# A change to a kernel

A Trainium2 kernel in raw Bass. Each change is traced through the code before it is run; then its result is given, and at the end why.

## The inputs

From the reference program:

~~~python
D_MODEL = 1024
BATCH = 1
SEQ = 512
DEPTH = 1
DEC_BATCH = 8
DEC_SEQ = 4
PAST_LEN = 2048
PAGE_SIZE = 128
SSM_WIDTH = D_MODEL // 2
SSM_GROUP = 16
SSM_GROUPS = SSM_WIDTH // SSM_GROUP
SSM_STATE = 64
NSA_HEADS = 8
HEAD_DIM = 64
NSA_WIDTH = NSA_HEADS * HEAD_DIM
NSA_KV = 2
NSA_REP = NSA_HEADS // NSA_KV
KV_WIDTH = NSA_KV * HEAD_DIM
BLK = 64
N_SEL = 16
WINDOW = 512
Q_CHUNK = 64
ROT_DIM = HEAD_DIM // 4
ROPE_THETA = 500000.0
MEM_LEN = 256
X_HEADS = 4
X_HEAD_DIM = 128
X_WIDTH = X_HEADS * X_HEAD_DIM
D_FF = 4 * D_MODEL
N_IN = SSM_WIDTH + NSA_WIDTH + 6 * KV_WIDTH + 3 * NSA_HEADS + 2 * D_MODEL
EPS = 1e-6
NEG_INF = -1e30
FORCE_SCORE = 1e4
F32 = jnp.float32
kernel_name = 'hybrid_s5_nsa_decode_step'
~~~

The reference program's inputs, by name, type and shape:

~~~text
x_prompt: float32 [1, 512, 1024]
x_sample: float32 [8, 4, 1024]
cache_nsa_kv: float32 [1, 160, 128, 4, 2, 64]
cache_win_kv: float32 [1, 8, 512, 2, 2, 64]
state_ssm: float32 [1, 8, 32, 64, 2]
cache_mem_kv: float32 [1, 8, 256, 2, 4, 128]
page_table: int32 [8, 16]
mem_prompt: float32 [1, 256, 1024]
g_mix_pre: float32 [1, 1024]
w_in: float32 [1, 1024, 3864]
ssm_lam_re: float32 [1, 32, 64]
ssm_lam_im: float32 [1, 32, 64]
ssm_log_dt: float32 [1, 32]
ssm_b_re: float32 [1, 32, 64, 16]
ssm_b_im: float32 [1, 32, 64, 16]
ssm_c_re: float32 [1, 32, 16, 64]
ssm_c_im: float32 [1, 32, 16, 64]
ssm_d: float32 [1, 512]
w_glu: float32 [1, 512, 512]
b_glu: float32 [1, 512]
cmp_pe_k: float32 [1, 64, 64]
w_cmpk1: float32 [1, 4096, 64]
w_cmpk2: float32 [1, 64, 64]
cmp_pe_v: float32 [1, 64, 64]
w_cmpv1: float32 [1, 4096, 64]
w_cmpv2: float32 [1, 64, 64]
w_br_ssm: float32 [1, 512, 1024]
w_br_nsa: float32 [1, 512, 1024]
w_out: float32 [1, 1024, 1024]
g_mix_post: float32 [1, 1024]
g_x_pre: float32 [1, 1024]
g_mem: float32 [1, 1024]
w_xq: float32 [1, 1024, 512]
w_xk: float32 [1, 1024, 512]
w_xv: float32 [1, 1024, 512]
w_xo: float32 [1, 512, 1024]
g_x_post: float32 [1, 1024]
g_mlp_pre: float32 [1, 1024]
w_up: float32 [1, 1024, 4096]
w_down: float32 [1, 4096, 1024]
g_mlp_post: float32 [1, 1024]
~~~

## The kernel

This version passes the check below. Parts that the changes do not touch are left out, as marked.

~~~python
import math
from contextlib import ExitStack
import numpy as np
import concourse.bass as bass
from concourse import mybir
F32 = mybir.dt.float32
F32R = mybir.dt.float32r
I32 = mybir.dt.int32
ALU = mybir.AluOpType
ACT = mybir.ActivationFunctionType
AX = mybir.AxisListType
P = 128
D = 1024
KD = D // P
TP, DB, DQ = 512, 8, 4
TS = DB * DQ
TOK = TP + TS
HALF = TOK // 2
NT = 5
# ... lines 20 to 23 left out
GP = G_SSM // 2
L = 8
NCH = TP // L
UROWS = NCH + 2 * DB
YROWS = NCH + DB
# ... lines 29 to 31 left out
WIN = 512
WT = WIN // P
# ... lines 34 to 44 left out
for _name, _n in (("ident", P), ("cos", NT * 8), ("sin", NT * 8), ("causal", P), ("cadd", 4 * 8), ("cmul", 4 * 8),
                  ("newadd", NG2 * TS), ("winadd", DQ), ("rows4", P), ("spread", NG2 * P), ("hmask", NH),
# ... lines 47 to 49 left out
CW = _w
def constants():
    c = np.zeros((P, CW), np.float32)
# ... lines 53 to 57 left out
    put("ident", np.eye(P))
# ... lines 59 to 61 left out
    pos[:, 4] = PAST + p % DQ
# ... lines 63 to 74 left out
    new = np.full((P, NG2, DB, DQ), NEG)
    for gg in range(NG2):
        for j in range(DQ):
# ... lines 78 to 80 left out
    put("winadd", np.where(np.arange(DQ)[None, :] > i[:, None], 0.0, NEG))
    put("rows4", (p[:, None] // 4) == (p[None, :] // 4))
    sp = np.zeros((TS, NG2, P))
    for gg in range(NG2):
        sp[(gg * 4 + b) * DQ + i, gg, p] = 1.0
# ... lines 86 to 90 left out
def hybrid_decoder_layer(nc, A, O):
    (y_prompt, y_sample, kv_prompt, kv_sample, win_prompt, win_sample, ssm_prompt, ssm_sample, mem_kv_prompt) = O
# ... lines 93 to 96 left out
    with ctx:
        sems = {}
        def sem(name):
            if name not in sems:
                sems[name] = ctx.enter_context(nc.semaphore(name))
            return sems[name]
# ... lines 103 to 108 left out
        page_ids = ctx.enter_context(nc.sbuf_tensor("page_ids", [1, DB * PAGES], I32))
# ... lines 110 to 119 left out
        consts = place(CW)
# ... lines 121 to 133 left out
        vc = place(DB * P).rearrange("p (b c) -> p b c", b=DB)
# ... lines 135 to 141 left out
        def C(name):
            o, n = _C[name]
            return consts[:, o:o + n]
        ident = C("ident")
# ... lines 146 to 150 left out
        psum = ctx.enter_context(nc.psum_tensor("banks", [P, 8, 512], F32))
        def bank(b, cols=512, at=0, rows=P):
            return psum[0:rows, b, at:at + cols]
        x_a = place(NT * D, R + 13312).rearrange("p (t c) -> p t c", t=NT)
# ... lines 155 to 158 left out
        eps = sm(1)
        ssq = sm(16)
        rms = sm(16)
# ... lines 162 to 178 left out
        c_in = place(512, R + 7680).rearrange("p (z g c) -> p z g c", z=2, g=GP)
# ... lines 180 to 195 left out
        h0raw = sm(256)
        hfp = sm(2 * GP).rearrange("p (z g) -> p z g", z=2)
        hfs = sm(2 * DB * GP).rearrange("p (z b g) -> p z b g", z=2, b=DB)
# ... lines 199 to 215 left out
        def cmp_arrived(cu):
            return sum(n * PAGES // 2 for c, (_, _, n) in enumerate(cmp_units[:cu + 1]) if c % 2 == cu % 2)
# ... lines 218 to 243 left out
        s_sel = place(PAST + TS, R + 5176)
        s_win = place(WIN + TS, R + 7256)
# ... lines 246 to 249 left out
        qbd = place(256, R + 25920).rearrange("p (b c) -> p b c", b=DB)
# ... lines 251 to 274 left out
        qz = place(DB * XH * 32, att0 + 7168).rearrange("p (b h c) -> p b h c", b=DB, h=XH)
# ... lines 276 to 348 left out
        index = {name: i for i, (name, _) in enumerate(chunks)}
        arrived, _n = [], [0] * RING
        for i, (_, parts) in enumerate(chunks):
# ... lines 352 to 397 left out
        def sample_head(h):
            b0 = pair_bank(("SO", 0))
            return psum[:, b0:b0 + 2, h * P:(h + 1) * P].rearrange("p s (j r) -> p s j r", r=32)[:, :, :, h * DQ:(h + 1) * DQ]
# ... lines 401 to 403 left out
        n_out = [0]
        STEPS = 4 * 4 * 4
        DN0 = index[("down", 0)] - SP0
        def h_tiles(t):
            p = (t % 16 * 2 + 4) % 32
            return hid0[:, p:p + 2, :]
        def store(eng, dst, src):
            eng.dma_start(dst, src).then_inc(outs_done, 16)
            n_out[0] += 16
        CMP1_AT = [7 + 8 * cu for cu in range(CU)]
        CMP2_AT = [at + 3 for at in CMP1_AT]
        assert CMP2_AT[-1] < 64
# ... lines 416 to 425 stand in the diff
            "scalar":
                "dt_ready sines pc_exp spT_out",
            "gpsimd":
                "x_zeroed mhalf_set eps_set zrow_set U_zeroed w1_zeroed qbd_zeroed qz_zeroed",
        }
        step_of = {n: (f"{e}_steps_done", i + 1) for e, names in once.items() for i, n in enumerate(names.split())}
        signalled = {}
        def step(name):
            return sem(step_of[name][0]), step_of[name][1]
        def signal(ins, name, n=1):
            if name in step_of:
                s, at = step_of[name]
                assert signalled.get(s, 0) == at - 1, (name, signalled)
                signalled[s] = at
                ins.then_inc(sem(s), 1)
            else:
                ins.then_inc(sem(name), n)
# ... lines 443 to 451 left out
        def tile_rows(t):
            return P if t < 4 else TS
# ... lines 454 to 458 left out
        def cmp_pages(eng, cu, half):
# ... lines 460 to 465 left out
            with eng.Fori(0, n * PAGES // 16) as n8:
                pages = page_numbers(eng, n8 * 8 + (s0 * PAGES + at))
                for i, page in enumerate(pages):
                    eng.dma_start(ck[cu][:, bass.ds(n8 * 8 + (at + i), 1), :],
                                  A["cache_nsa_kv"][0][bass.ds(page, 1), :, v].rearrange("n p g d -> p n (g d)"))\
                        .then_inc(sem(f"cmp_pages_{cu % 2}_{half}"), 16)
# ... lines 472 to 480 left out
                        eng.dma_start(kv_pg[:, b, kc * 4 + i:kc * 4 + i + 1, :],
                                      A["cache_nsa_kv"][0][bass.ds(page, 1), :, 2:4].rearrange("n p z g d -> p n (z g d)"))\
                            .then_inc(sem(f"kv_in_{kc}"), 16)
        block = ctx.enter_context(nc.Block())
        @block.sync
        def _(sp):
            nxt = [0]
            def weights(n=1):
                for _ in range(n):
                    i = nxt[0]
                    nxt[0] += 1
                    if i >= RING:
# ... lines 493 to 508 stand in the diff
            sp.dma_start(lamrow[0:GP, 2, 0:2], A["ssm_log_dt"][0].rearrange("(g m) -> g m", m=2))\
                .then_inc(sem("lam_in"), 16)
            for z, n in enumerate(("ssm_b_re", "ssm_b_im")):
                v = A[n][0].rearrange("(g m) s c -> m s g c", m=2)
                for m in range(2):
                    sp.dma_start(b_in[m * 64:m * 64 + 64, z], v[m]).then_inc(sem("bc_in"), 16)
            for z, n in enumerate(("ssm_c_re", "ssm_c_im")):
                v = A[n][0].rearrange("(a g m) c s -> a g c m s", a=2, m=2)
                for a in range(2):
                    for g in range(8):
                        sp.dma_start(c_raw[g * 16:g * 16 + 16, z, a, :].rearrange("c (m s) -> c m s", m=2), v[a, g])\
                            .then_inc(sem("bc_in"), 16)
            sp.dma_start(drow[:, :], A["ssm_d"][0].partition_broadcast(P)).then_inc(sem("bc_in"), 16)
            sp.dma_start(h0raw[:, :], A["state_ssm"][0].rearrange("b (g m) s z -> (b g) (m s z)", m=2))\
# ... lines 523 to 528 left out
            weights(9)
            store_gate(6)
            store_gate(7)
            weights(1)
            store_gate(8)
            store_gate(9)
            weights(1)
            store_gate(10)
            store_gate(11)
            weights(1)
            sp.wait_ge(sem("pages_in"), 16)
            cache = A["cache_nsa_kv"][0]
            for cu in range(CU):
# ... lines 542 to 552 left out
                if cu == 1:
                    weights(1)
                if cu % 3 == 0:
                    pe = A[("cmp_pe_k", "cmp_pe_v")[cu // 3]][0]
                    for h in range(2):
                        for g in range(2):
                            sp.dma_start(ck[cu][h * 64:h * 64 + 64, NP0 + 4, g * 64:g * 64 + 64], pe)\
                                .then_inc(sem("pe_in"), 16)
                if cu == 0:
                    for v2, name in enumerate(("w_cmpk2", "w_cmpv2")):
                        for h in range(2):
                            sp.dma_start(w2[h * 64:h * 64 + 64, v2, :], A[name][0]).then_inc(sem("w2_in"), 16)
            win = A["cache_win_kv"][0]
            for gg in range(NG2):
# ... lines 567 to 577 stand in the diff
            sp.wait_ge(sem("nsa_s_out"), NG2)
            for j in range(2):
                sp.wait_ge(sem(f"gates_out_{j}"), 16 * 3)
            for m in EARLY:
                sp.dma_start(g0_tiles[m] if m < 8 else g1[:, m - 8], gate_dram[(m - 6) * P:(m - 5) * P, :])\
                    .then_inc(sem("gates_in"), 16)
            sp.dma_start(gP[:, :], A["g_mix_post"][0].partition_broadcast(P)).then_inc(sem("gP_in"), 16)
            sp.dma_start(gX[:, :], A["g_x_pre"][0].partition_broadcast(P)).then_inc(sem("gX_in"), 16)
            weights(index[("outA", 3)] - nxt[0])
            def keys(b):
                if b >= 3:
                    sp.wait_ge(sem("kxs_T"), b - 2)
                sp.dma_start(kslots[b % 3], A["cache_mem_kv"][0, b, :, 0].rearrange("(t p) h d -> p t (h d)", p=P))\
# ... lines 591 to 594 left out
            sp.dma_start(x[0:TS, 4, :], A["x_sample"].rearrange("b q c -> (b q) c")).then_inc(sem("x2_in"), 16)
            for b in range(3):
                keys(b)
            weights(index[("xoA", 1)] - nxt[0])
            for b in range(3, 5):
                keys(b)
            weights(2)
            for b in range(5, DB):
                keys(b)
            sp.wait_ge(sem("late_mm"), late_at[("SS", 1)] + 1)
            for b in range(DB):
                if b == 4:
                    sp.wait_ge(sem("kxs_T"), DB)
# ... lines 608 to 612 left out
            sp.dma_start(gX[:, :], A["g_mlp_pre"][0].partition_broadcast(P)).then_inc(sem("gX_in"), 16)
            weights(index[("down", 6)] - nxt[0])
            sp.wait_ge(sem("late_mm"), len(late))
            sp.dma_start(gb2[:, :], A["g_mlp_post"][0].partition_broadcast(P)).then_inc(sem("gb2_in"), 16)
            weights(len(chunks) - nxt[0])
            sp.wait_ge(sem("y_done"), NT)
            sp.dma_start(y_prompt[0].rearrange("(t p) c -> p t c", p=P), x[:, 0:4, :]).then_inc(sem("y_stored"), 16)
            sp.dma_start(y_sample.rearrange("b q c -> (b q) c"), x[0:TS, 4, :]).then_inc(sem("y_stored"), 16)
            sp.wait_ge(sem("y_stored"), 32)
        @block.gpsimd
        def _(pool):
            signal(pool.memset(x_a[:, 4, :], 0.0), "x_zeroed")
            signal(pool.memset(mhalf, -0.5), "mhalf_set")
# ... lines 626 to 639 stand in the diff
                             (win_prompt[0, 0].rearrange("(t p) z g d -> p t (z g d)", p=P), kvt[:, 0:4, 512:768])):
                pool.dma_start(dst, src).then_inc(sem("kv_stored"), 16)
            for_b = win_sample[0].rearrange("b n z g d -> b n (z g d)")
            pool.dma_start(for_b[:, WIN - DQ:WIN, :], kvt[0:TS, 4, 512:768]).then_inc(sem("kv_stored"), 16)
            pool.wait_ge(*step("q_read"))
            signal(pool.memset(U[64:UROWS], 0.0), "U_zeroed")
            pool.wait_ge(*step("U_zeroed"))
            pool.wait_ge(sem("us_out"), 32)
            us_s = us_dram[TP:TOK].rearrange("(b q) c -> b q c", q=DQ)
            pool.dma_start(U[0:NCH], us_dram[0:TP].rearrange("(n j) c -> n j c", j=L)).then_inc(sem("U_in"), 16)
            pool.dma_start(U[NCH:NCH + DB, 0:DQ], us_s).then_inc(sem("U_in"), 16)
            pool.dma_start(U[NCH + DB:UROWS, DQ:L], us_s).then_inc(sem("U_in"), 16)
# ... lines 652 to 657 left out
            store(pool, ssm_prompt[0, 0].rearrange("(g m) s z -> g (m s z)", m=2), hout[0:GP, 0:256])
            store(pool, ssm_sample[0].rearrange("b (g m) s z -> (b g) (m s z)", m=2), hout[:, 256:512])
# ... lines 660 to 672 left out
            def inverse_rms(n):
                for _ in range(n):
                    e = rms_n[0]
                    rms_n[0] += 1
                    n_rows = TS if squares[e][1] == 4 else P
# ... lines 678 to 698 left out
        def _(pe):
# ... lines 700 to 713 left out
            def chunk(name, k, n):
                i = index[name]
                pe.wait_ge(w_sem[i % RING], arrived[i])
                return slot(i, k, n)
            def prenorm_T(tag, tiles, b0=4):
                for t in tiles:
                    pe.wait_ge(sem("tokens_normed"), normed[tag] + t + 1)
                    if t >= 2:
                        pe.wait_ge(sem("xT_out"), normed[tag] + t - 1)
                    n = tile_rows(t) if tag != "mem" else P
                    src = memn if tag != "mix" else xn
                    for k in range(KD):
# ... lines 726 to 732 stand in the diff
            pe.wait_ge(*step("gains_ready"))
            pe.wait_ge(sem("xT_out"), NT)
            def back(m):
                M = 24 if m == 14 else P
                pe.wait_ge(sem("lin_out"), done_unit(("in", m)))
                if m >= 2:
                    pe.wait_ge(sem("tok_ready"), m - 1)
                f = fT[:, m % 2]
                for t in range(NT):
                    n = tile_rows(t)
                    ins = pe.transpose(bank(4 + 2 * (m % 2) + t // 4, M, (t % 4) * P, rows=n),
                                       f[0:M, tok0(t):tok0(t) + n], ident[0:M, 0:M])
                signal(ins, "back_T")
            def gates(ms):
                for m in ms:
                    c = chunk(("gate", m // 2), KD, 256)
                    linear(("gate", m), lambda k: c[:, k, (m % 2) * P:(m % 2) * P + P], actT, KD)
            for m in range(15):
                c = chunk(("in", m // 2), KD, 256 if m < 14 else 24)
                if m == 14:
# ... lines 753 to 777 stand in the diff
            for n in range(8):
                if n == 0:
                    pe.wait_ge(*step("bp_ready"))
                if n >= 2:
                    pe.wait_ge(sem("m1_out"), n - 1)
                for i in range(4):
                    q = n * 4 + i
                    ins = pe.transpose(bank(4 + n % 2, P, i * P), BP[:, q // GP, q % GP], ident)
                signal(ins, "m1_T")
            for g in range(GP):
                for z in range(2):
                    ins = mm(bank(6, 32, g * 32), BP[:, z, g], cblk[:, z, g], start=(z == 0), stop=(z == 1))
            signal(ins, "lags_mm")
            pe.wait_ge(*step("roped"))
# ... lines 792 to 794 left out
            for i, s in enumerate(srcs):
                if i >= 2:
                    pe.wait_ge(sem("qk_out"), i - 1)
                for t in range(4):
                    pe.transpose(bank(4 + i % 2, P, t * P), s[:, t, :], ident)
                ins = pe.transpose(bank(7, TS, i * TS), s[0:TS, 4, :], ident[0:TS, 0:TS])
# ... lines 801 to 805 left out
            for n in range(6):
                if n >= 2:
                    pe.wait_ge(sem("ut_out"), n - 1)
                for g in range(n * 6, min(n * 6 + 6, G_SSM)):
                    ins = pe.transpose(bank(6 + n % 2, UROWS, (g - n * 6) * UROWS),
                                       U2[g // 16][0:UROWS, g % 16, :], ident[0:UROWS, 0:UROWS])
# ... lines 812 to 819 left out
            signal(ins, "z_mm")
# ... lines 821 to 837 left out
            for z in range(2):
                pe.transpose(bank(4, P, z * P, rows=GP), hfp[:, z], ident)
                ins = pe.transpose(bank(4, P, 256 + z * P), hfs[:, z], ident)
            signal(ins, "hfin_T")
            pe.wait_ge(sem("y_out"), 8)
            pe.wait_ge(*step("ssm_states"))
            for n in range(8):
# ... lines 845 to 847 left out
                for j in range(4):
                    i = half * 4 + j
                    ins = pe.transpose(bank(4 + n % 2, YROWS, j * YROWS), y_sb[0:YROWS, L - 1 - i, ct * P:(ct + 1) * P],
                                       ident[0:YROWS, 0:YROWS])
# ... lines 852 to 856 left out
            def cmp1(cu):
                (v, s0, ns), first = cmp_units[cu], cu % 3 == 0
                pe.wait_ge(sem("w1_in"), 64 * (v + 1))
                for half in range(2):
                    pe.wait_ge(sem(f"cmp_pages_{cu % 2}_{half}"), 16 * cmp_arrived(cu))
# ... lines 862 to 894 left out
            for i in range(N + 3):
# ... lines 896 to 902 left out
                if 2 <= i < N + 2:
# ... lines 904 to 908 left out
                    for kt in range(qt + 1):
                        ins = pe.transpose(bank(2 + j % 2, P, kt * P), p_sb[:, j % 2, kt * P:(kt + 1) * P], ident)
# ... lines 911 to 933 left out
            signal(ins, "sc_done")
            pe.wait_ge(*step("pc_ready"))
            for n in range(8):
                if n >= 2:
                    pe.wait_ge(sem("pcT_out"), n - 1)
                for i in range(4):
                    h = n * 4 + i
                    ins = pe.transpose(bank(2 + n % 2, P, i * P, rows=8), pc_s[:, h * 8:h * 8 + 8], ident)
# ... lines 942 to 949 left out
            for qt in range(4):
# ... lines 951 to 953 left out
                for r in range(REP):
                    ins = pe.transpose(bank(6 + qt % 2, P, r * P), o_acc[:, qt, r * P:(r + 1) * P], ident)
                signal(ins, "o_T")
            pe.wait_ge(sem("nsa_out"), 4)
            for gg in range(NG2):
                if gg:
                    pe.wait_ge(sem("nsa_s_out"), gg)
                signal(mm(bank(6, 24), C("spread")[0:TS, gg * P:(gg + 1) * P], gtk[0:TS, 4, :], start=True, stop=True),
# ... lines 962 to 969 left out
                for u in range(5 + 1):
                    if u < 5:
                        kc = KC_ORDER[u]
                        for b in range(4):
# ... lines 974 to 980 left out
                            for i in range(4):
                                ins = pe.transpose(bank(KT_BANKS[b], P, i * P), kv_pg[:, b, kc % 4 * 4 + i, 0:P], ident)
# ... lines 983 to 1000 left out
                signal(pe.transpose(bank(7, P, 64, rows=32), pcs, ident), "pcs_T")
                for n in range(6):
# ... lines 1003 to 1010 left out
                    if n < 4:
                        for i in range(4):
                            ins = pe.transpose(bank(b_, P, i * P), s_sel[:, (n * 4 + i) * P:(n * 4 + i + 1) * P], ident)
                    elif n == 4:
                        pe.transpose(bank(b_, P, 0, rows=TS), s_sel[:, PAST:PAST + TS], ident)
                        ins = pe.transpose(bank(b_, P, P, rows=TS), s_win[:, WIN:WIN + TS], ident)
                    else:
                        for i in range(4):
                            ins = pe.transpose(bank(b_, P, i * P), s_win[:, i * P:(i + 1) * P], ident)
# ... lines 1020 to 1027 left out
                for b in range(4):
                    pv(b, pT_sel[0:TS, 16], kvt[0:TS, 4, 384:512])
                for b in range(4):
                    pv(b, pT_win[0:TS, 4], kvt[0:TS, 4, 640:768])
# ... lines 1032 to 1040 left out
                signal(pe.transpose(bank(7, P, 384), so_sb, ident), "so_T")
# ... lines 1042 to 1057 left out
            for h in range(XH):
                for t in range(2):
                    ins = pe.transpose(bank(6 + h // 2, P, (h % 2) * 256 + t * P), kx[:, t, h * P:(h + 1) * P], ident)
# ... lines 1061 to 1120 left out
            def post_T(i, t):
# ... lines 1122 to 1127 left out
                for k in range(KD):
                    ins = pe.transpose(bank(b + k // 4, P, (k % 4) * P, rows=n), yT[:, k, tok0(t):tok0(t) + n], ident)
                signal(ins, "post_T")
            def pre_T(t):
# ... lines 1132 to 1137 left out
                for k in range(KD):
                    ins = pe.transpose(bank(2 + k // 4, n, (k % 4) * P), nrm[0:n, q % 2, k * P:(k + 1) * P], ident[0:n, 0:n])
                signal(ins, "pre_T")
            def keys_T(b):
                pe.wait_ge(sem(f"k_win_{b % 3}"), 16 * NG2 + 16 * (b // 3 + 1))
                b0 = pair(("K", b), sem("kxsT_out"), b + 1)
                for h in range(XH):
                    for m in range(2):
                        ins = pe.transpose(bank(b0 + h // 2, P, (h % 2) * 256 + m * P), kslots[b % 3][:, m, h * P:(h + 1) * P], ident)
# ... lines 1147 to 1159 left out
                b0 = pair(("S", t), sem("px_exp"), 4 * i + 4)
# ... lines 1161 to 1164 left out
            def probs_T(t):
# ... lines 1166 to 1168 left out
                for h in range(XH):
                    for m in range(2):
                        ins = pe.transpose(bank(2 + h // 2, P, (h % 2) * 256 + m * P), px[:, i % 2, h, m * P:(m + 1) * P], ident)
# ... lines 1172 to 1235 left out
            for i in range(4):
                ins = pe.transpose(bank(b0, P, i * P), ss[:, i // 2, (i % 2) * P:(i % 2) * P + P], ident)
# ... lines 1238 to 1249 left out
            for i in range(8):
                ins = pe.transpose(bank(b0 + i // 4, P, (i % 4) * P), o_s[:, i // 4, (i % 4) * P:(i % 4) * P + P], ident)
# ... lines 1252 to 1301 left out
                                         stop=(t % 16 == 15 and i == 1 and z == 2))
                signal(ins, "down_mm")
            pe.wait_ge(sem("down_out"), 16)
            for t in range(NT):
                if t >= 2:
                    pe.wait_ge(sem("y_done"), t - 1)
                n = tile_rows(t)
                for k in range(KD):
                    ins = pe.transpose(bank(4 + 2 * (t % 2) + k // 4, P, (k % 4) * P, rows=n), y2T[:, k, tok0(t):tok0(t) + n], ident)
                signal(ins, "y2_T")
        @block.scalar
        def _(act):
# ... lines 1314 to 1319 stand in the diff
                own.wait()
                signal(fn(rms[:, t:t + 1], ssq[:, t:t + 1], ACT.Sqrt, bias=eps, scale=1.0 / D), "rms_mix")
            lr = lamrow
            act.wait_ge(sem("lam_in"), 48)
            signal(fn(lr[0:GP, 2, 0:2], lr[0:GP, 2, 0:2], ACT.Exp), "dt_ready")
            def take(name, f, M=P):
                u = unit[name]
                act.wait_ge(sem("lin_done"), u + 1)
                for h in range(2):
                    signal(f(h, bank(2 * (u % 2) + h, HALF, rows=M), slice(h * HALF, (h + 1) * HALF)), "lin_out")
            for m in range(15):
                if m == 1:
                    act.wait_ge(*step("half_angles"))
                    own(fn(lr[0:GP, 10, :], lr[0:GP, 8, :], ACT.Sin))
                    signal(fn(lr[0:GP, 11, :], lr[0:GP, 9, :], ACT.Sin), "sines")
                if m >= 2:
                    act.wait_ge(sem("back_T"), m - 1)
                if m < 14:
                    take(("in", m), lambda h, ps, s: fn(fT[:, m % 2, s], ps, ACT.Copy))
                else:
                    take(("in", m), lambda h, ps, s: fn(fT[0:24, m % 2, s], ps, ACT.Sigmoid), 24)
            def early_gate(m):
                if m - 6 >= 2:
                    act.wait_ge(sem(f"gates_out_{m % 2}"), 16 * ((m - 6) // 2))
                take(("gate", m), lambda h, ps, s: fn(stage[m % 2][:, s], ps, ACT.Sigmoid))
# ... lines 1345 to 1348 left out
            for a in range(2):
                signal(fn(U2[a][0:UROWS].rearrange("p g (j c) -> p g j c", c=C_SSM),
# ... lines 1351 to 1353 left out
            for n in range(8):
# ... lines 1355 to 1359 left out
                if half == 0:
                    own(fn(yg[:, ct, TP:TOK].rearrange("p (b i) -> p i b", i=DQ), ps[:, :, NCH:YROWS], ACT.Gelu_apprx_tanh))
                signal(fn(yg[:, ct, 0:TP].rearrange("p (n i) -> p i n", i=L)[:, half * 4:half * 4 + 4, :],
                          ps[:, :, 0:NCH], ACT.Gelu_apprx_tanh), "yT_out")
            for m in range(4):
                take(("glu", m), lambda h, ps, s: fn(sg[:, m, s], ps, ACT.Sigmoid, bias=bglu[:, m:m + 1]))
            def cmp_gelu(cu):
                (v, s0, ns), first = cmp_units[cu], cu % 3 == 0
                act.wait_ge(sem("cmp_done"), cu + 1)
                if first:
                    own(fn(cbias[:, v:v + 1], bank(6, 1, 2 * (NP0 + 4)), ACT.Copy))
# ... lines 1371 to 1374 left out
                for h in range(2):
                    rows = slice(h * 64, h * 64 + 64)
                    ins = fn(hz[rows, cu % 2, :, 0:n, h].rearrange("p g n -> p n g"),
# ... lines 1378 to 1383 left out
            for i in range(64):
# ... lines 1385 to 1389 left out
                signal(fn(p_sb[:, i % 2, 0:n], bank(S_BANKS[i % 3], n), ACT.Exp, bias=nmx[:, i:i + 1],
# ... lines 1391 to 1394 left out
            signal(fn(pc_e, pc_s, ACT.Exp), "pc_exp")
            for gg in range(NG2):
                act.wait_ge(sem("pcs_max"), gg + 1)
                signal(fn(pcs, bank(7, 32), ACT.Exp, bias=sst[:, 0:1], accum_out=sst[:, 1:2]), "pcs_exp")
                for u in range(20):
# ... lines 1400 to 1402 left out
                    signal(fn(keys_page(b, kc), bank(KT_BANKS[b]).rearrange("p (n k) -> p n k", n=4), ACT.Copy), "kt_out")
                act.wait_ge(sem("sel_max"), gg + 1)
                signal(fn(s_sel, s_sel, ACT.Exp, bias=sst[:, 2:3], accum_out=sst[:, 3:4]), "sel_exp")
                signal(fn(s_win, s_win, ACT.Exp, bias=sst[:, 4:5], accum_out=sst[:, 5:6]), "sel_exp")
# ... lines 1407 to 1410 left out
                for m in (range(5) if gg == 0 else (5,)):
                    take(("gate", m), lambda h, ps, s: fn(g0_tiles[m][:, s], ps, ACT.Sigmoid))
            squares_n = [0]
            def square(kind, t, src, junk_, *wait):
# ... lines 1415 to 1421 left out
                signal(fn(junk_[0:n], src, ACT.Square, accum_out=sq2[0:n, e:e + 1]), "squares")
            for m in range(12, 16):
# ... lines 1424 to 1426 left out
                take(("gate", m), lambda h, ps, s: fn(dst[:, s], ps, ACT.Sigmoid))
# ... lines 1428 to 1430 left out
            def split_hi(n):
# ... lines 1432 to 1435 left out
                signal(fn(w_hi[:, n % 2], ring[:, i % RING, :], ACT.Copy), "w_hi")
            act.wait_ge(sem("mem_stored"), 32)
            for m in range(KD):
                act.wait_ge(sem("merged"), m + 1)
                signal(fn(A_hi[:, m, :], g0_tiles[m], ACT.Copy), "a_hi")
            split_hi(0)
            split_hi(1)
            def y_take(i, half, m):
# ... lines 1444 to 1446 left out
                signal(fn(yT[:, m, toks], bank(late_at[name] % 2, N), ACT.Copy), "proj_out")
            def q_take(half, m):
# ... lines 1449 to 1451 left out
                signal(fn(qxT[:, m, toks], bank(v % 2, N), ACT.Copy, scale=XD ** -0.5), "q_out")
# ... lines 1453 to 1459 left out
            def pre_hi(i, t):
                n = tile_rows(t)
                act.wait_ge(sem("pre_T"), NT * i + TILES.index(t) + 1)
                signal(fn(A_hi[:, :, tok0(t):tok0(t) + n],
                          psum[:, 2:4, :].rearrange("p b (k t) -> p (b k) t", k=4)[:, :, 0:n], ACT.Copy), "c_hi")
            def keys_take(b):
# ... lines 1466 to 1469 left out
                signal(fn(kxsT[b].rearrange("p h m -> p (h m)"), psum[:, b0:b0 + 2, :].rearrange("p b c -> p (b c)"),
                          ACT.Copy), "kxsT_out")
            def scores_take(s_):
                v = late_at[("SS", s_)]
                act.wait_ge(sem("late_mm"), v + 1)
                signal(fn(ss[:, s_, :], bank(v % 2, 256), ACT.Copy), "ss_out")
            def exp(t):
# ... lines 1477 to 1480 left out
                for h in range(XH):
                    signal(fn(px[:, i % 2, h, :], bank(b0 + h // 2, 256, (h % 2) * 256), ACT.Exp,
                              bias=xst[:, i * 8 + h:i * 8 + h + 1], accum_out=xst[:, i * 8 + 4 + h:i * 8 + 5 + h]), "px_exp")
            def heads_hi(t):
                v = late_at[("OT", t)]
                act.wait_ge(sem("late_mm"), v + 1)
                signal(fn(A_hi[:, 0:XH, tok0(t):tok0(t) + P], bank(v % 2).rearrange("p (h t) -> p h t", h=XH), ACT.Copy), "oT_hi")
# ... lines 1488 to 1544 left out
            for s_ in range(2):
                signal(fn(ss[:, s_, :], ss[:, s_, :], ACT.Exp, bias=sst2[:, s_:s_ + 1], accum_out=sst2[:, 2 + s_:3 + s_]), "sp_exp")
# ... lines 1547 to 1549 left out
            signal(fn(pTs.rearrange("p s q -> p (s q)"), bank(v % 2), ACT.Copy), "spT_out")
            for s_ in range(2):
                v = late_at[("SPV", s_)]
                act.wait_ge(sem("late_mm"), v + 1)
                signal(fn(o_s[:, s_, :], bank(v % 2), ACT.Copy), "so2_out")
            act.wait_ge(*step("so2_T"))
            for h in range(XH):
                signal(fn(A_hi[:, h, TP:TOK].rearrange("p (s j q) -> p s j q", s=2, q=DQ), sample_head(h), ACT.Copy), "oT_hi")
# ... lines 1558 to 1581 left out
            def up_take(half, m):
# ... lines 1583 to 1585 left out
                signal(fn(hid(m)[:, toks], bank(v % 2, N), ACT.Relu), "up_out")
# ... lines 1587 to 1605 left out
            for t in range(STEPS + 2):
                if t < STEPS:
# ... lines 1608 to 1611 left out
                    signal(fn(h_split[:, t % 3, 0], h_tiles(t), ACT.Copy), "h_hi")
# ... lines 1613 to 1615 left out
                if t % 16 == 1 and t > 1:
                    m = t // 16 - 1
                    act.wait_ge(sem("down_mm"), 16 * (m + 1))
                    for j in range(2):
                        for h in range(2):
                            signal(fn(y2T[:, 2 * m + j, h * HALF:(h + 1) * HALF], bank(4 * (m % 2) + 2 * j + h, HALF), ACT.Copy),
# ... lines 1622 to 1627 left out
        def _(dve):
# ... lines 1629 to 1649 left out
            def prenorm(tag, src, ntiles, dst, j0, tmp, b0=4, before=None):
# ... lines 1651 to 1664 left out
                for t in range(ntiles):
# ... lines 1666 to 1670 left out
                    link(dve.reciprocal(rstd[0:n, r], rms[0:n, r]))
# ... lines 1672 to 1676 left out
            dve.wait_ge(*step("vecs_T"))
            signal(cp(pv, bank(0, 36)), "gains_ready")
            dve.wait_ge(*step("gains_ready"))
            prenorm("mix", x_a, NT, actT, 0, xn)
            lr = lambda i: lamrow[0:GP, i, :]
            def setup():
# ... lines 1683 to 1690 left out
                link(ts(k, k, -ROUND, None, ALU.add))
                c1 = 6.28125
                c2 = float(np.float32(TWO_PI - c1) .view(np.uint32) & 0xFFFFF000 and
                           np.array([np.float32(TWO_PI - c1).view(np.uint32) & 0xFFFFF000], np.uint32).view(np.float32)[0])
                c3 = TWO_PI - c1 - c2
                for i, c in enumerate((c1, c2, c3)):
                    link(stt(r, k, -c, th if i == 0 else r, ALU.mult, ALU.add))
                link(ts(lr(8), r, 0.5, math.pi / 2, ALU.mult, ALU.min))
                link(ts(lr(8), lr(8), -math.pi / 2, None, ALU.max))
                link(ts(lr(9), lr(8), -1.0, None, ALU.mult))
                link(tt(lr(9), lr(9), lr(8), ALU.max))
                signal(ts(lr(9), lr(9), -1.0, math.pi / 2, ALU.mult, ALU.add), "half_angles")
# ... lines 1703 to 1713 stand in the diff
                sh, ch, cm1, sn = lr(10), lr(11), lr(14), lr(15)
                link(tt(cm1, sh, sh, ALU.mult))
                link(tt(sn, sh, ch, ALU.mult))
                link(ts(cm1, cm1, -2.0, None, ALU.mult))
                link(ts(sn, sn, 2.0, None, ALU.mult))
                link(ts(w, m, 1.0, None, ALU.add))
# ... lines 1720 to 1725 stand in the diff
                link(tt(lr(18), lr(18), lr(19), ALU.add))
                link(dve.reciprocal(lr(18), lr(18)))
                link(tt(lr(5), lr(17), lre, ALU.mult))
                link(tt(lr(6), lr(16), lim, ALU.mult))
                link(tt(lr(7), lr(16), lre, ALU.mult))
                link(tt(lr(8), lr(17), lim, ALU.mult))
                link(tt(lr(5), lr(5), lr(6), ALU.add))
                link(tt(lr(7), lr(7), lr(8), ALU.subtract))
                link(tt(lr(2), lr(5), lr(18), ALU.mult))
                link(tt(lr(3), lr(7), lr(18), ALU.mult))
                link(ts(lr(0), lr(17), 1.0, None, ALU.add))
                link(cp(lr(1), lr(16)))
                link(ts(lr(4), cm1, 1.0, None, ALU.add))
                link(cp(lr(5), sn))
                link(tt(lr(6), w, w, ALU.mult))
                own.wait()
                link(tt(lr(6), lr(6), lr(6), ALU.mult))
                signal(tt(lr(6), lr(6), lr(6), ALU.mult), "lam_ready")
# ... lines 1744 to 1753 stand in the diff
                    if z == 0:
# ... lines 1755 to 1760 stand in the diff
                    link(cp(pw[:, z, 1, :], lam_s[:, z, :]))
                own.wait()
                pt = pwt.rearrange("p (z n g) -> p z n g", z=2, n=4)
                for n in (1, 2, 4):
                    cmul([pw[:, z, n + 1:2 * n + 1, :] for z in range(2)],
# ... lines 1766 to 1782 stand in the diff
                    link(cp(cblk[s, 0, :, m, :], c_in[s, 0]))
                    link(ts(cblk[s, 1, :, m, :], c_in[s, 1], -1.0, None, ALU.mult))
                own.wait()
                mark("bp_ready")
                yield
                for i in range(L):
                    cmul([M2[:, z, :, i, :] for z in range(2)], pwb(L - i), [c_in[:, z] for z in range(2)], mt)
                    own.wait()
                    if i % 3 == 2:
                        yield
                link(ts(M2[:, 1].rearrange("p g j c -> p (g j c)"), M2[:, 1].rearrange("p g j c -> p (g j c)"), -1.0, None,
                        ALU.mult))
                while True:
                    yield
# ... lines 1797 to 1802 left out
                if m < 14:
                    return kvt[:, :, (m - 8) * P:(m - 7) * P]
                return gtk
            for m in range(15):
                dve.wait_ge(sem("back_T"), m + 1)
                M = 24 if m == 14 else P
                scale = HD ** -0.5 if 4 <= m < 8 else 1.0
                dst = token_tile(m)
                b = 4 + 2 * (m % 2)
                own(ts(dst[0:TS, 4, :], bank(b + 1, M, 0, rows=TS), scale, None, ALU.mult))
                signal(ts(dst[:, 0:4, :], bank(b, 4 * P).rearrange("p (t c) -> p t c", t=4)[:, :, 0:M], scale, None,
                          ALU.mult), "tok_ready")
# ... lines 1815 to 1820 stand in the diff
                      for n in ("cos", "sin")]
                h4 = tile[rows, t0:t1, :].rearrange("p t (h d) -> p t h d", d=HD)
                x1, x2 = h4[:, :, :, 0:8], h4[:, :, :, 8:16]
                tmp = [rope_t[rows, z, 0:nt * heads * 8].rearrange("p (t h f) -> p t h f", t=nt, h=heads) for z in range(2)]
                own(tt(tmp[0], x2, cs[1], ALU.mult))
                own(tt(tmp[1], x1, cs[1], ALU.mult))
                own.wait()
                own(tt(x1, x1, cs[0], ALU.mult))
                own(tt(x2, x2, cs[0], ALU.mult))
                own.wait()
                own(tt(x1, x1, tmp[0], ALU.subtract))
                return tt(x2, x2, tmp[1], ALU.add)
            for kind in (0, 2, 4):
                for t0, t1, rows in ((0, 4, slice(0, P)), (4, 5, slice(0, TS))):
# ... lines 1835 to 1838 left out
            signal(ins, "roped")
            for t0, t1, rows in ((0, 4, slice(0, P)), (4, 5, slice(0, TS))):
                dve.wait_ge(*step("roped"))
# ... lines 1842 to 1853 left out
            dve.wait_ge(*step("lags_mm"))
# ... lines 1855 to 1859 left out
            own(cp(qT[:, :, TP:TOK], bank(7, 4 * TS).rearrange("p (r t) -> p r t", r=4)))
            signal(cp(kT[:, :, TP:TOK], bank(7, 2 * TS, 4 * TS).rearrange("p (b t) -> p b t", b=2)), "qk_out")
# ... lines 1862 to 1891 left out
            dve.wait_ge(*step("z_mm"))
# ... lines 1893 to 1910 left out
            h0v = [h0raw[:, z * P:(z + 1) * P].rearrange("p (b g) -> p b g", b=DB) for z in range(2)]
# ... lines 1912 to 1916 left out
            cmul([hfs[:, z] for z in range(2)], [bc(pw[:, z, 4:5, :], [P, DB, GP]) for z in range(2)], h0v,
                 [rt[:, z * 8:z * 8 + 2, :].rearrange("p a n -> p (a n)").rearrange("p (b g) -> p b g", b=DB) for z in range(2)])
# ... lines 1919 to 1928 left out
            dve.wait_ge(*step("hfin_T"))
# ... lines 1930 to 1998 left out
            dve.wait_ge(*step("sc_done"))
# ... lines 2000 to 2030 left out
            for g in range(2):
                s = slice(g * 64, g * 64 + 64)
                for r in range(REP):
                    own(cp(qbd[s].rearrange("p b (g q r) -> p b g q r", g=2, q=DQ)[:, :, g, :, r],
                           qT[s, r, TP:TOK].rearrange("p (b q) -> p b q", q=DQ)))
            own.wait()
            mark("qbd_ready")
            for gg in range(NG2):
# ... lines 2039 to 2062 left out
                for u, kc in enumerate(KC_ORDER):
# ... lines 2064 to 2069 left out
                    else:
                        own(tt(s_win[:, 0:DQ], ps[:, 0:DQ], C("winadd"), ALU.add))
                        signal(cp(s_win[:, DQ:WIN], ps[:, DQ:WIN]), "s_out")
                dve.wait_ge(sem("snew_mm"), gg + 1)
                na = C("newadd")[:, gg * TS:(gg + 1) * TS]
                own(tt(s_sel[:, PAST:PAST + TS], bank(6, TS, 128), na, ALU.add))
                own(tt(s_win[:, WIN:WIN + TS], bank(6, TS, 160), na, ALU.add))
# ... lines 2077 to 2090 left out
                for n in range(6):
# ... lines 2092 to 2095 left out
                    elif n == 4:
                        own(cp(pT_sel[0:TS, 16, :], bank(b_, P, 0, rows=TS)))
                        signal(cp(pT_win[0:TS, 4, :], bank(b_, P, P, rows=TS)), "ps_out")
# ... lines 2099 to 2103 left out
                for g in range(2):
                    s = slice(g * 64, g * 64 + 64)
                    src = psum[s, 7, 384:512].rearrange("p (b g q r) -> p g r b q", b=4, g=2, q=DQ)[:, g]
                    dst = nsaT[s, :, TP + gg * 16:TP + gg * 16 + 16].rearrange("p r (b q) -> p r b q", q=DQ)
# ... lines 2108 to 2220 left out
            for h in range(XH):
                ins = cp(qz[:, :, h, h * DQ:(h + 1) * DQ], qxT[:, h, TP:TOK].rearrange("p (b q) -> p b q", q=DQ))
# ... lines 2223 to 2249 left out
            for h in range(XH):
                signal(tt(A_lo[:, h, TP:TOK].rearrange("p (s j q) -> p s j q", s=2, q=DQ), sample_head(h),
                          A_hi[:, h, TP:TOK].bitcast(F32).rearrange("p (s j q) -> p s j q", s=2, q=DQ), ALU.subtract), "oT_lo")
# ... lines 2253 to 2304 left out
_INS = ["x_prompt", "x_sample", "cache_nsa_kv", "cache_win_kv", "state_ssm", "cache_mem_kv", "page_table", "mem_prompt",
# ... lines 2306 to 2309 left out
_OUTS = [(1, TP, D), (DB, DQ, D), (1, 1, TP, 4, NKV, HD), (1, DB, DQ, 4, NKV, HD), (1, 1, WIN, 2, NKV, HD),
         (1, DB, WIN, 2, NKV, HD), (1, 1, G_SSM, S_SSM, 2), (1, DB, G_SSM, S_SSM, 2), (1, 1, MEM, 2, XH, XD)]
def kernel(**inputs):
# ... lines 2313 to 2315 left out
    arrays, A = {}, {}
    for name in _INS + ["consts"]:
        a = np.ascontiguousarray(constants() if name == "consts" else inputs[name])
        arrays[f"in_{name}"] = a
        A[name] = nc.dram_tensor(f"in_{name}", a.shape, mybir.dt.from_np(a.dtype), kind="ExternalInput").ap()
# ... lines 2321 to 2324 left out
~~~

## The check

Each version is built for the chip and then run in the instruction-level simulator with its race detector on. The run must end, and the outputs must be finite and agree with the reference within bounds. A version can fail by a data race, a semaphore race, a deadlock, NaN or inf, wrong values, a read of memory that it has not written, or a refusal by the build. The simulator fills memory that was never written with NaN and refuses most reads of bytes that still belong to an earlier tile.

## Change 1, to the kernel above

~~~diff
--- before.py
+++ after.py
@@ -416,10 +416,10 @@
         S_BANKS = (0, 1, 7)
         once = {
             "tensor":
-                "vecs_T lam_T c_T h0_T lags_mm z_mm hfin_T sc_done "
+                "vecs_T lam_T h0_T c_T lags_mm z_mm hfin_T sc_done "
                 "kx_T so2_T",
             "vector":
-                "gains_ready half_angles lam_ready lam_out c_out h0_out bp_ready roped "
+                "gains_ready half_angles lam_ready lam_out h0_out c_out bp_ready roped "
                 "q_roped lags_ready q_read z_out h_ready hfin_ready ssm_states ssm_read "
                 "pc_shifted pc_ready prompt_attn_done qbd_ready qz_ready sp_max "
                 "sp_ready",
@@ -493,16 +493,20 @@
                         sp.wait_ge(*freed(i - RING))
                     for dst, src in chunks[i][1]:
                         sp.dma_start(dst, src).then_inc(w_sem[i % RING], 16)
-            sp.dma_start(consts[:, :], A["consts"]).then_inc(sem("consts_in"), 16)
-            sp.wait_ge(*step("x_zeroed"))
-            for t in range(4):
+            def x_load(t):
                 sp.dma_start(x_a[:, t, :], A["x_prompt"][0, t * P:(t + 1) * P, :]).then_inc(sem(f"x_in_{t}"), 16)
-            sp.dma_start(x_a[0:TS, 4, :], A["x_sample"].rearrange("b q c -> (b q) c")).then_inc(sem("x_in_4"), 16)
+            x_load(0)
+            sp.dma_start(ident, A["consts"][:, 0:P]).then_inc(sem("ident_in"), 16)
             for i, n in enumerate(("g_mix_pre", "g_x_pre", "g_mlp_pre", "g_mem")):
                 sp.dma_start(vecs[i * 8:i * 8 + 8, :], A[n][0].rearrange("(k p) -> k p", p=P))\
                     .then_inc(sem("vecs_in"), 16)
             sp.dma_start(vecs[32:36, :], A["b_glu"][0].rearrange("(k p) -> k p", p=P)).then_inc(sem("vecs_in"), 16)
+            for t in range(1, 4):
+                x_load(t)
+            sp.wait_ge(*step("x_zeroed"))
+            sp.dma_start(x_a[0:TS, 4, :], A["x_sample"].rearrange("b q c -> (b q) c")).then_inc(sem("x_in_4"), 16)
             weights(2)
+            sp.dma_start(consts[:, P:CW], A["consts"][:, P:CW]).then_inc(sem("tables_in"), 16)
             for i, n in enumerate(("ssm_lam_re", "ssm_lam_im")):
                 sp.dma_start(lamrow[0:GP, i, :], A[n][0].rearrange("(g m) s -> g (m s)", m=2))\
                     .then_inc(sem("lam_in"), 16)
@@ -567,11 +571,14 @@
                 sel_pages(sp, gg, 0)
                 if gg == 0:
                     sp.wait_ge(*step("prompt_attn_done"))
+                else:
+                    weights(1)
                 for b in range(4):
                     w = win[gg * 4 + b].rearrange("(n p) z g d -> z p n (g d)", p=P)
                     sp.wait_ge(sem("s_mm"), gg * 20 + b + 1)
                     sp.dma_start(kv_pg[:, b, 0:WT, 0:P], w[0]).then_inc(sem(f"k_win_{b}"), 16)
                     sp.dma_start(v_win[:, b], w[1]).then_inc(sem("v_win_in"), 16)
+            weights(1)
             sp.wait_ge(sem("sample_pv"), 4 * NG2)
             for t in range(2):
                 sp.dma_start(memx[:, t, :], A["mem_prompt"][0, t * P:(t + 1) * P, :]).then_inc(sem("mem_in"), 16)
@@ -626,14 +633,14 @@
             signal(pool.memset(eps, EPS), "eps_set")
             pool.memset(hz, 0.0)
             signal(pool.memset(zrow[0:112, :], 0.0), "zrow_set")
-            for b in range(DB):
-                store(pool, win_sample[0, b, 0:WIN - DQ], A["cache_win_kv"][0, b, DQ:WIN])
             pool.wait_ge(*step("zrow_set"))
             pool.dma_start(gk_dram[P:P + 112, :], zrow[0:112, :]).then_inc(sem("gk_out"), 16)
             pool.wait_ge(sem("tok_ready"), 4)
             pool.dma_start(us_dram[0:TP].rearrange("(t p) c -> p t c", p=P), u_tok[:, 0:4, :])\
                 .then_inc(sem("us_out"), 16)
             pool.dma_start(us_dram[TP:TOK], u_tok[0:TS, 4, :]).then_inc(sem("us_out"), 16)
+            for b in range(DB):
+                store(pool, win_sample[0, b, 0:WIN - DQ], A["cache_win_kv"][0, b, DQ:WIN])
             pool.wait_ge(*step("roped"))
             for dst, src in ((kv_prompt[0, 0].rearrange("(t p) z g d -> p t (z g d)", p=P), kvt[:, 0:4, 0:512]),
                              (kv_sample[0].rearrange("b q z g d -> (b q) (z g d)"), kvt[0:TS, 4, 0:512]),
@@ -726,7 +733,7 @@
                         ins = pe.transpose(bank(b0 + 2 * (t % 2) + k // 4, n, (k % 4) * P), src[0:n, t % 2, k * P:(k + 1) * P],
                                            ident[0:n, 0:n])
                     signal(ins, "tokens_T")
-            pe.wait_ge(sem("consts_in"), 16)
+            pe.wait_ge(sem("ident_in"), 16)
             pe.wait_ge(sem("vecs_in"), 80)
             signal(pe.transpose(bank(0, 36), vecs[0:36, :], ident[0:36, 0:36]), "vecs_T")
             prenorm_T("mix", range(NT))
@@ -753,25 +760,28 @@
                     linear(("in", m), lambda k: c[:, k, 0:24], actT, KD, 24)
                 else:
                     linear(("in", m), lambda k: c[:, k, (m % 2) * P:(m % 2) * P + P], actT, KD)
+                if m == 6:
+                    pe.wait_ge(*step("h0_out"))
+                if m == 8:
+                    pe.wait_ge(*step("c_out"))
                 if m >= 1:
                     back(m - 1)
-                if m == 2:
+                if m == 5:
                     pe.wait_ge(*step("lam_ready"))
-                    pe.wait_ge(sem("tok_ready"), 2)
+                    pe.wait_ge(sem("tok_ready"), 4)
                     for v in range(7):
                         ins = pe.transpose(bank(7, GP, 256 + v * GP), lamrow[0:GP, v, :], ident[0:GP, 0:GP])
                     signal(ins, "lam_T")
-                    pe.wait_ge(*step("lam_out"))
                     pe.wait_ge(sem("bc_in"), BC_IN)
+                    for z in range(2):
+                        ins = pe.transpose(bank(7, P, z * P), h0raw.rearrange("p (s z) -> p z s", z=2)[:, z], ident)
+                    signal(ins, "h0_T")
+                if m == 7:
+                    pe.wait_ge(sem("tok_ready"), 6)
                     for z in range(2):
                         for a in range(2):
                             ins = pe.transpose(bank(7, P, (z * 2 + a) * P), c_raw[:, z, a, :], ident)
                     signal(ins, "c_T")
-                    pe.wait_ge(*step("c_out"))
-                    for z in range(2):
-                        ins = pe.transpose(bank(7, P, z * P), h0raw.rearrange("p (s z) -> p z s", z=2)[:, z], ident)
-                    signal(ins, "h0_T")
-                    pe.wait_ge(*step("h0_out"))
             back(14)
             gates((6,))
             pe.wait_ge(sem("tok_ready"), 15)
@@ -1314,6 +1324,7 @@
             own = Own(act, "act_steps")
             fn = act.activation
             act.wait_ge(*step("eps_set"))
+            own(fn(rms[:, 15:16], eps, ACT.Sqrt))
             for t in range(NT):
                 act.wait_ge(sem(f"x_in_{t}"), 16)
                 own(fn(junk, x_a[:, t, :], ACT.Square, accum_out=ssq[:, t:t + 1]))
@@ -1703,11 +1714,14 @@
                 link(ts(a, a, -60.0, 1.0 / 64, ALU.max, ALU.mult))
                 m, w = lr(12), lr(13)
                 link(ts(m, a, 1.0 / 8, 1.0, ALU.mult, ALU.add))
+                yield
                 for n in (7, 6, 5, 4, 3, 2):
                     link(tt(m, m, a, ALU.mult))
                     link(ts(m, m, 1.0 / n, 1.0, ALU.mult, ALU.add))
                 link(tt(m, m, a, ALU.mult))
-                for _ in range(6):
+                for i in range(6):
+                    if i == 2:
+                        yield
                     link(ts(w, m, 2.0, None, ALU.add))
                     link(tt(m, m, w, ALU.mult))
                 dve.wait_ge(*step("sines"))
@@ -1720,6 +1734,7 @@
                 link(tt(lr(5), m, cm1, ALU.mult))
                 link(tt(lr(16), w, sn, ALU.mult))
                 link(tt(lr(17), m, cm1, ALU.add))
+                yield
                 link(tt(lr(18), lre, lre, ALU.mult))
                 link(tt(lr(19), lim, lim, ALU.mult))
                 link(tt(lr(17), lr(17), lr(5), ALU.add))
@@ -1744,10 +1759,6 @@
                 yield
                 dve.wait_ge(*step("lam_T"))
                 signal(cp(lam_s.rearrange("p v g -> p (v g)"), bank(7, 7 * GP, 256)), "lam_out")
-                dve.wait_ge(*step("c_T"))
-                signal(cp(c_in.rearrange("p z g c -> p (z g c)"), bank(7)), "c_out")
-                dve.wait_ge(*step("lam_out"))
-                dve.wait_ge(*step("c_out"))
                 dve.wait_ge(*step("h0_T"))
                 for z in range(2):
                     ins = cp(h0raw[:, z * P:(z + 1) * P], bank(7, P, z * P))
@@ -1755,6 +1766,7 @@
                         link(ins)
                 signal(ins, "h0_out")
                 yield
+                dve.wait_ge(*step("lam_out"))
                 link(dve.memset(pw[:, 0, 0, :], 1.0))
                 link(dve.memset(pw[:, 1, 0, :], 0.0))
                 for z in range(2):
@@ -1766,17 +1778,23 @@
                          [bc(pw[:, z, n:n + 1, :], [P, n, GP]) for z in range(2)],
                          [pw[:, z, 1:n + 1, :] for z in range(2)], [pt[:, z, 0:n, :] for z in range(2)])
                     own.wait()
+                yield
+                dve.wait_ge(*step("c_T"))
+                signal(cp(c_in.rearrange("p z g c -> p (z g c)"), bank(7)), "c_out")
                 dve.wait_ge(sem("bc_in"), BC_IN)
                 wv = [bc(lam_s[:, 2 + z, :].unsqueeze(2), [P, GP, C_SSM]) for z in range(2)]
                 mt = [mtmp[:, z] for z in range(2)]
                 cmul([bb[:, z] for z in range(2)], wv, [b_in[:, z] for z in range(2)], mt)
                 own.wait()
+                yield
                 pwb = lambda n: [bc(pw[:, z, n, :].unsqueeze(2), [P, GP, C_SSM]) for z in range(2)]
                 for j in range(L):
                     cmul([BP[:, z, :, j, :] for z in range(2)], pwb(L - 1 - j), [bb[:, z] for z in range(2)], mt)
                     if j == 3:
                         yield
                 own.wait()
+                yield
+                dve.wait_ge(*step("c_out"))
                 link(dve.memset(cblk.rearrange("p z g m c -> p (z g m c)"), 0.0))
                 for m in range(2):
                     s = slice(m * 64, m * 64 + 64)
@@ -1815,6 +1833,7 @@
                 if m <= 12:
                     next(steps)
             dve.wait_ge(sem("tok_ready"), 15)
+            dve.wait_ge(sem("tables_in"), 16)
             def rope(t0, t1, rows, tile, heads):
                 nt = t1 - t0
                 cs = [bc(C(n)[rows].rearrange("p (t f) -> p t f", t=NT)[:, t0:t1, :].unsqueeze(2), [rows.stop, nt, heads, 8])
~~~

### Trace

1. Hunks in order.
- `once`: swaps to `h0_T c_T` (tensor counts 3, 4) and `h0_out c_out` (vector counts 5, 6).
- SP start: `ident` loaded alone on `ident_in`, `consts[:, P:CW]` on `tables_in`; `x_load(0..3)` move ahead of `x_zeroed`.
- SP, in and behind the `gg` loop: two added `weights(1)`; ring slots, `freed` waits.
- Pool: the `win_sample` stores move after the `us_out` DMAs.
- PE: `consts_in` becomes `ident_in`; bank 7 transposes move to m = 5 (`lam_T`, `h0_T`) and m = 7 (`c_T`); the wait on `lam_out` before them is removed; `h0_out` waited at m = 6, `c_out` at m = 8.
- ACT: added Sqrt into `rms[:, 15:16]` from `eps`.
- DVE `setup`: six more yields; `c_in` copy moved; `lam_out`, `c_out` waits moved; `tables_in` wait before `rope`.

2. Do the `signal` asserts hold? PE signals `vecs_T, lam_T, h0_T, c_T`; DVE signals `lam_ready, lam_out, h0_out, c_out, bp_ready`. Both follow the new lists, so the counts run 1, 2, 3, 4 and 3, 4, 5, 6, 7.

3. Constants. `ident` is the first entry, offset 0, width P, which matches `A["consts"][:, 0:P]`. PE waits `ident_in` 16 before its first transpose. `cos` and `sin` are read in `rope`, after `dve.wait_ge(sem("tables_in"), 16)`; `winadd` and `newadd` come later on DVE. PE's `C("spread")` comes after `pe.wait_ge(*step("roped"))`, and `roped` is signalled after that DVE wait. Any other `consts_in` waits are not printed.

4. `x_a`. The memset writes tile 4; `x_load(t)` writes tiles 0 to 3. The one DMA into tile 4 still follows `sp.wait_ge(*step("x_zeroed"))`.

5. ACT's new Sqrt. `eps` is read after `eps_set`. `rms` has 16 columns, so column 15 is in range; the loop writes columns 0 to 4. The loop's `own.wait()` covers the new instruction before the next Sqrt. SBUF in and out is legal for ScalarE.

6. Placement of the `setup` segments. `next(steps)` runs after `tok_ready` of m, for m = 0 to 12: 13 calls. The new PE waits `lam_ready` at m = 5, after `back(4)`. Printed yields ahead of `lam_ready`: three new ones, plus one old one in the left-out lines if the `sines` wait is separate from `half_angles`. That makes `lam_ready` segment 4 or 5, run after DVE m = 3 or 4; both are reachable, since `back_T` is 5 by then. Taking 5:
- segment 6 (`lam_out`, `h0_out`) after DVE m = 5
- 7 powers; 8 (`c_out`, `bb`) after m = 7
- 9, 10 `BP`; 11 `cblk`, `bp_ready`; 12, 13 the `M2` yields at i = 2, 5.

7. Is there a cycle at m = 5 and 6? DVE must finish m = 5 before segment 6, which needs `back_T` ≥ 6, that is `back(5)`. PE issues `back(5)` at its m = 6, after `pe.wait_ge(*step("h0_out"))`. With the numbering of step 6, `h0_out` comes after DVE m = 5, which waits on `back(5)`, which waits on `h0_out`: a deadlock. So the numbering decides the matter.

8. Numbering resolved against the passing code. There, PE at m = 2 did `back(1)` (`back_T` = 2), then waited `lam_ready`, then `lam_out`, `c_out`, `h0_out`, all before `back(2)`. DVE can only have passed m = 0 and m = 1, so the `lam_T` segment ran no later than the call after m = 1, and `lam_ready` no later than the call after m = 0, unless priming calls precede the loop (left out). Three yields added ahead shift these to m = 3 and m = 4 at the latest. The latest case: `lam_ready` after m = 3, `h0_out` segment after m = 4. It needs `back_T` ≥ 5, issued at PE m = 5 before `lam_T`. No cycle; step 6's offset is corrected by one. Then powers after m = 5, `c_T` segment after m = 6, needing `back(6)` at PE m = 7, which precedes `c_T`. PE waits `c_out` at m = 8 before `back(7)`. This fits.

9. Does the generator finish? Latest case: `bb` with m = 6, `BP` at 7 and 8, `cblk` at 9, `M2` at 10, 11, 12 (i = 0–2, 3–5, 6–7 and the negation). The call after m = 12 completes it exactly.

10. Bank 7 against `back`. `back(m)` for odd m writes banks 6 and 7, tile 4 at bank 7 columns 0–127, rows 0–31. At PE m = 5 the last odd one is `back(3)`, and `tok_ready` ≥ 4 covers DVE's read of it. At m = 7 it is `back(5)`, covered by `tok_ready` ≥ 6. `back(5)` follows `h0_out` (count 5, after `lam_out` count 4), `back(7)` follows `c_out`.

11. Bank 7 inside m = 5. PE writes columns 256 to 256 + 7·16 = 368 and signals `lam_T`. DVE runs `dve.wait_ge(*step("lam_T"))` and at once `cp(lam_s..., bank(7, 7 * GP, 256))`, all 128 partitions. PE meanwhile passes only `pe.wait_ge(sem("bc_in"), BC_IN)` and writes `bank(7, P, z * P)`, columns 0–255, all 128 partitions. What orders these writes against the DVE read? The old `pe.wait_ge(*step("lam_out"))` stood here and is removed. `bc_in` is a DMA count and says nothing of DVE. DVE waits `h0_T` only after the `lam_s` copy. So a TensorE write and a VectorE read of bank 7, in the same quadrants, are unordered. The Trainium skill, page "PSUM — Partial Sum Buffer", states that two engines on one bank and quadrant collide even at disjoint columns, and that guarding must go by bank, not by address. DVE, having finished m = 4, waits on `lam_T`, so its read can start while the two `h0` transposes run.

12. `h0raw`. PE reads it under `bc_in`; DVE overwrites it after `h0_T`. `lam_s` reads follow the moved `lam_out` wait, and `c_in` reads follow `c_out`.

13. Added `weights(1)`. Each waits `freed(i - RING)` on SP before the `k_win` loads of gg = 1 and before `mem_in`. PE runs gate chunks inside gg = 0 (ACT takes gates 0–4 there), which can free such slots; the `freed` table and chunk order are left out. `weights(index[("outA", 3)] - nxt[0])` absorbs the count.

14. Pool stores. DRAM to DRAM, rows `0:WIN - DQ`, disjoint from the later `WIN - DQ:WIN` write; the `n_out` total is unchanged.

15. Weighing. The deadlock suspicion closes in step 8, and the constants, `x_a` and the asserts close on printed lines. The fault that stands is step 11: on every schedule the `h0` transposes into bank 7 have no order against the `lam_s` copy out of bank 7. A hang from the extra `weights(1)` is only possible and comes far later. The forecast is a data race in the form of a PSUM bank conflict at m = 5.

Verdict before the run: it fails with a data race (chance of passing: 22 in 100).

### Result

The version failed with a data race.

~~~text
PsumBankConflict: PSUM bank conflict (core 0): DVE READ(banks) and the earlier PE WRITE(banks) both use PSUM bank 7, partitions 0-31, and nothing orders them: the earlier instruction is PE instruction #171 and engine DVE is only synchronized with PE instructions through #169.
Prior Instruction I-5817 :  PE Matmult out=[dt.float32@banks_set+3712:[[4096, 128], [1, 128]]] in=[dt.float32@arena_set:[[35932, 128], [1, 128]], dt.float32@arena_set+1862:[[35932, 128], [2, 128]]] start_tensor_calc=True stop_tensor_calc=True is_transpose=True tile_size=(128, 128) tile_position=(0, 0)  update:S[tensor_steps_done]++1
Current Instruction I-14812 : DVE TensorCopy wait:S[tensor_steps_done]>=2 out=[dt.float32@upper_set+16384:[[16968, 128], [1, 112]]] in=[dt.float32@banks_set+3840:[[4096, 128], [1, 112]]]  update:S[vector_steps_done]++1
~~~

## Trying a fix

Step 11 found it. The PE write at 3712 (7·512 + 128, #171) is the second `h0_T` transpose; the DVE read of 112 columns at 3840 is the `lam_s` copy, ordered only through #169. PE needs the removed `lam_out` wait back before both transposes.

~~~diff
--- before.py
+++ after.py
@@ -773,4 +773,5 @@
                         ins = pe.transpose(bank(7, GP, 256 + v * GP), lamrow[0:GP, v, :], ident[0:GP, 0:GP])
                     signal(ins, "lam_T")
+                    pe.wait_ge(*step("lam_out"))
                     pe.wait_ge(sem("bc_in"), BC_IN)
                     for z in range(2):
~~~

The `lam_s` copy now ends before either `h0_T` transpose writes bank 7. DVE reaches `lam_out` after m = 4 and needs only `back(4)`, already issued, so no cycle arises. Counts do not move. The `c_T` writes are guarded by `h0_out` and `tok_ready` 6, and `back(7)` by `c_out`. What remains is a hidden fault in the left-out lines: `freed` behind the two `weights(1)`, reused arena space, or a leftover `consts_in` wait. Chance of passing: 83 in 100.

The patched version passed the check.

The pass confirms that the restored `lam_out` wait closes the conflict and no second fault stops the simulator; no chip ran it. It cures the fault and gives up issuing the `h0raw` transposes, and what follows them on PE, before the `lam_s` copy ends. "needs only `back(4)`" is false: the copy also waits on `lam_T`, and `lam_ready` on `sines`, both reachable. The call after m = 4 and the `freed` and `consts_in` risks rested on left-out lines.

## Why change 1 failed

The Trainium skill, page "PSUM — Partial Sum Buffer", gives the rule: two engines must be kept apart per bank and quadrant, not per address. Before the change `pe.wait_ge(*step("lam_out"))` held PE's next bank 7 writes until the `lam_s` copy had finished.

On a chip, by that page, an overlap raises `PSUM_COLLISION` (status 1004) and can give the reader wrong `lam_s` values (not run).

The trace in hindsight. Step 11 decided it, naming the reported pair and the removed `lam_out` wait. Step 6's assumed placement, "segment 6 (`lam_out`, `h0_out`) after DVE m = 5", was one call late: the latest is m = 4, as step 8 corrected. Steps 6 to 9 rested on left-out lines, as did step 11's remark that DVE waits on `lam_T`. Step 3 left other `consts_in` waits open, and the readers of `causal`, `cadd`, `cmul`, `rows4` and `hmask` are not printed, so step 15 overstated when it said the constants "close on printed lines". Step 13 left the `freed` table open. The patched version keeps those lines, so in the simulator neither they nor the cycle of step 7 stop the run.

To carry over. When instructions that use free columns of one PSUM bank are regrouped and a wait between them is dropped, check that every two accesses by different engines to the same bank and quadrant are ordered: one of the two must wait, directly or through other waits, for a count that covers the other. Disjoint columns in the same bank and quadrant give no protection.
